# A change to a kernel

A Trainium2 kernel in Tile. Each change is traced through the code before it is run; then its result is given, and at the end why.

## The inputs

From the reference program:

~~~python
D_MODEL = 1024
BATCH = 1
SEQ = 256
DEPTH = 1
NSA_HEADS = 8
NSA_GROUPS = 2
NSA_HPG = NSA_HEADS // NSA_GROUPS
HEAD_DIM = 64
NSA_DIM = NSA_HEADS * HEAD_DIM
NSA_KV_DIM = NSA_GROUPS * HEAD_DIM
CMP_BLOCK = 32
CMP_STRIDE = 16
CMP_HIDDEN = 256
SEL_BLOCK = 64
SEL_TOPN = 16
WINDOW = 512
Q_BLOCK = 128
SEL_Q_BLOCK = 32
FORCE_BONUS = 1.0e4
ATTN_SCALE = HEAD_DIM ** -0.5
RWKV_HEADS = 8
RWKV_HEAD_DIM = 64
RWKV_DIM = RWKV_HEADS * RWKV_HEAD_DIM
LORA_W = 64
LORA_A = 64
LORA_G = 128
RWKV_GN_EPS = 64e-5
N_BUCKETS = 32
MAX_DISTANCE = 128
PEER_HEADS = 8
N_KEYS = 128
N_EXPERTS = N_KEYS * N_KEYS
PEER_KEY_DIM = 128
PEER_HALF = PEER_KEY_DIM // 2
PEER_TOPK = 16
PEER_TOKEN_BLOCK = 128
ALPHA = (2.0 * DEPTH) ** 0.25
BETA = (8.0 * DEPTH) ** -0.25
LN_EPS = 1e-5
NEG = -1e30
RWKV_COLS = 3 * RWKV_DIM + LORA_W + LORA_A + LORA_G
IN_SIZES = (NSA_DIM,) + (NSA_KV_DIM,) * 6 + (3 * NSA_HEADS, RWKV_COLS, 2 * D_MODEL)
D_IN = int(sum(IN_SIZES))
~~~

The reference program's inputs, by name, type and shape:

~~~text
x: float32 [1, 256, 1024]
ln_in_g: float32 [1024]
ln_in_b: float32 [1024]
rel_bias: float32 [32, 8]
w_in: float32 [1, 1024, 5144]
token_mu: float32 [1, 1792]
cmp_pos: float32 [1, 2, 32, 64]
cmp_w1: float32 [1, 2, 2048, 256]
cmp_b1: float32 [1, 2, 256]
cmp_w2: float32 [1, 2, 256, 64]
cmp_b2: float32 [1, 2, 64]
rwkv_w0: float32 [1, 512]
rwkv_w2: float32 [1, 64, 512]
rwkv_a0: float32 [1, 512]
rwkv_a2: float32 [1, 64, 512]
rwkv_g2: float32 [1, 128, 512]
rwkv_k_k: float32 [1, 512]
rwkv_k_a: float32 [1, 512]
rwkv_r_k: float32 [1, 8, 64]
rwkv_lnx_g: float32 [1, 512]
rwkv_lnx_b: float32 [1, 512]
w_o_nsa: float32 [1, 512, 1024]
w_o_rwkv: float32 [1, 512, 1024]
w_out: float32 [1, 1024, 1024]
ln_mix_g: float32 [1, 1024]
ln_mix_b: float32 [1, 1024]
peer_w_query: float32 [1, 1024, 1024]
peer_sub_keys: float32 [1, 8, 2, 128, 64]
peer_u: float32 [1, 16384, 1024]
peer_v: float32 [1, 16384, 1024]
ln_ffn_g: float32 [1, 1024]
ln_ffn_b: float32 [1, 1024]
~~~

## The kernel

This version passes the check below. Parts that the changes do not touch are left out, as marked.

~~~python
import math
from contextlib import ExitStack
import numpy as np
import concourse.bass as bass
import concourse.tile as tile
from concourse import mybir
from concourse._compat import with_exitstack
F32 = mybir.dt.float32
F32R = mybir.dt.float32r
BF16 = mybir.dt.bfloat16
I32 = mybir.dt.int32
U8 = mybir.dt.uint8
U32 = mybir.dt.uint32
AF = mybir.ActivationFunctionType
OP = mybir.AluOpType
AX = mybir.AxisListType
S, D, P = 256, 1024, 128
NT = S // P
KD = D // P
NP = 4
D_IN = 5144
ALPHA = 2.0 ** 0.25
LN_EPS = 1e-5
GN_EPS = 64e-5
NEG = -1e30
DEC = -math.exp(-0.5)
GC0 = 0.044715
GC1 = math.sqrt(2.0 / math.pi)
LEVELS = 7
NG, NT2 = 7, 4
AHEAD = 2
SIDE0, SIDE1 = 5.95, 1.8
N1 = 100
US = 76
HC, AHEADC = 5, 4
LAG = 5
RET1 = [124, 133, 141, 152, 162, 167, 181]
VB, VH, VL, SPENT = 4, 2, 2, 1
# ... lines 39 to 42 left out
C_LO, C_G, C_K, C_R, C_V, C_KC, C_VC, C_Q, C_KS, C_KW, C_MG = 0, 1, 2, 6, 10, 14, 15, 16, 20, 21, 22
N_CH = 38
PRM = ["w0", "a0", "k_k", "k_a", "lnx_g", "lnx_b", "r_k"]
CA = [("ident", 128), ("prm", 44), ("lnT", 32), ("iota", 128)]
CBK = [("bones", 128), ("cen", 128), ("lora", 512), ("g2", 512)]
CBF = [("lvl", LEVELS * 128), ("scan1", NP * 129)]
CC0 = [("flip", 128), ("pos", 32), ("cw2", 256), ("rbd", 32), ("sum4", 32)]
CCK = [("cm31", 1), ("gsel", 8), ("CB", 256)]
CD = [("sk", 1024)]
PACKS = [("ca", CA), ("cb", CBK), ("cbf", CBF), ("cc0", CC0), ("cc", CCK), ("cd", CD)]
def _tables():
# ... lines 54 to 69 left out
    c["sum4"] = np.tile(np.eye(32, dtype=np.float32), (4, 1))
    c["iota"] = np.tile(np.arange(P, dtype=np.float32), (P, 1))
    return c
def _buckets(d):
    d = np.maximum(d, 0)
    large = 16 + (np.log(np.maximum(d, 1).astype(np.float32) / np.float32(16))
                  / np.float32(math.log(128 / 16)) * np.float32(16)).astype(np.int32)
    return np.where(d < 16, d, np.minimum(large, 31))
def layout(inp):
# ... lines 79 to 132 left out
    s_, t_ = np.arange(P)[:, None], np.arange(P)[None, :]
# ... lines 134 to 139 left out
    o["neg1"] = np.tile(np.where(d >= 0, 0.0, NEG).astype(np.float32), (8, 1))
# ... lines 141 to 152 left out
def body(ctx: ExitStack, tc: tile.TileContext, I: dict, out: bass.AP, dbg=None, mark=lambda n: None):
    nc = tc.nc
    V, A, G, T, SY = nc.vector, nc.scalar, nc.gpsimd, nc.tensor, nc.sync
    def pool(stack, name, side):
        return stack.enter_context(tc.tile_pool(name=name, bufs=1, side=side, reuse_waits="tile"))
# ... lines 158 to 161 left out
    ps = ctx.enter_context(tc.tile_pool(name="psum", bufs=1, space=bass.MemoryType.PSUM))
    dr = ctx.enter_context(tc.tile_pool(name="dram", bufs=1, space=bass.MemoryType.DRAM))
    PSB = {"A": 2, "B": 3, "C": 2, "D": 1}
    def psum(shape, name, tag="C"):
        return ps.tile(shape, F32, name=name, tag=tag, bufs=PSB[tag])
    def gblk(shape, name, dt=F32):
        return bk.tile(shape, dt, name=name, tag="g", bufs=NG)
    def tmp(shape, name, bufs=2, dt=F32):
        return sb.tile(shape, dt, name=name, tag="t_" + name, bufs=bufs)
    def ktmp(shape, name, bufs=2):
        return kp.tile(shape, F32, name=name, tag="t_" + name, bufs=bufs)
    def bcast(ap, shape):
        return ap.to_broadcast(shape)
    def t2(shape, name, dt=F32):
        return sb.tile(shape, dt, name=name, tag="t2", bufs=NT2)
    def rt(shape, name):
        return sb.tile(shape, F32, name=name, tag="r_" + name)
    xs = []
    for ti in range(NT):
        x = sb.tile([P, D], F32, name="x", tag="t4", bufs=2)
        (SY, A)[ti].dma_start(x, I["x"][ti * P:(ti + 1) * P, :])
        xs.append(x)
    cs = {}
    def load_pack(name):
        items = dict(PACKS)[name]
        w = sum(n for _, n in items) + (256 if name == "cbf" else 0)
        if name == "cc0":
            t = sb.tile([P, w], F32, name=name, tag="t4", bufs=2)
        else:
            t = gblk([P, w], name) if name == "cbf" else {"ca": kp, "cd": bk}.get(name, cp).tile([P, w], F32, name=name)
        SY.dma_start(t, I[name])
        if name == "cbf":
            r = t
            t = cp.tile([P, w - 256], BF16, name="masks")
            A.activation(t, r[:, 0:w - 256], AF.Copy)
            amask = cp.tile([P, 256], U8, name="amask")
# ... lines 198 to 211 left out
    pr = {n: prm[:, 14 + 4 * i:18 + 4 * i] for i, n in enumerate(PRM)}
    b2k = prm[:, 42:43]
    lnT = cs["lnT"].rearrange("p (a k) -> p a k", a=4)
    def ln_params(i):
        t = gblk([P, 2, D], "lnp")
        SY.dma_start(t, bass.AP(tensor=I["ln"].tensor, offset=I["ln"].offset + 2 * i * D,
                                ap=[[0, P], [D, 2], [1, D]]))
        return t
    res, last = {}, {}
    def ln_stats(xin, mv):
        st = ktmp([P, 2, 6], "lnst")
        xv = xin.rearrange("p (c f) -> p c f", c=2)
        for c in range(2):
            V.bn_stats(st[:, c, :], xv[:, c, :])
        V.bn_aggr(mv, st)
    def layer_norm(xin, o):
        mv = ktmp([P, 2], "lnmv")
        ln_stats(xin, mv)
        rs = ktmp([P, 1], "lnrs")
        V.tensor_scalar(rs, mv[:, 1:2], LN_EPS, None, op0=OP.add)
        last["sqrt"] = A.activation(rs, rs, AF.Sqrt)
        V.reciprocal(rs, rs)
        V.tensor_scalar(o, xin, mv[:, 0:1], rs, op0=OP.subtract, op1=OP.mult)
    def copy(i, o, s):
        A.activation(o, s, AF.Copy)
    def transpose_to(dst, src, n, name, tag="C"):
        for k0 in range(0, n, 4):
            m = min(4, n - k0)
            p = psum([P, 4, P], name, tag)
            for k in range(m):
                T.transpose(p[:, k, :], src(k0 + k), ident)
            copy(k0 // 4, dst[:, k0:k0 + m, :], p[:, :m, :])
    def ln_transpose(xn, dst, li):
        for k0 in range(0, KD, 4):
            p = psum([P, 4, P], "pt")
            for k in range(4):
                T.transpose(p[:, k, :], xn[:, (k0 + k) * P:(k0 + k + 1) * P], ident)
            for k in range(4):
                g_, b_ = lnT[:, li, k0 + k:k0 + k + 1], lnT[:, li + 1, k0 + k:k0 + k + 1]
                if k0:
                    V.tensor_scalar(dst[:, k0 + k, :], p[:, k, :], g_, b_, op0=OP.mult, op1=OP.add)
                else:
                    A.activation(dst[:, k0 + k, :], p[:, k, :], AF.Identity, scale=g_, bias=b_)
    mark('ln_in')
    def split(hl, w, eng, hi=None):
        if hi is V:
            V.tensor_copy(hl[0], w)
        else:
            last["hi"] = A.activation(hl[0], w, AF.Copy)
        last["lo", eng] = ins = eng.tensor_tensor(hl[1], w, hl[0].bitcast(F32), op=OP.subtract)
        return ins
    def split_chunk(w, eng, hi_eng=None):
        hl = gblk([P, 2, KD, P], "hl", F32R)
        split((hl[:, 0], hl[:, 1]), w, eng, hi_eng)
        return hl[:, 0], hl[:, 1]
    hs = []
    hd_ = dr.tile([NT, P, D], F32, name="hd")
    for ti in range(NT):
# ... lines 270 to 275 left out
        h = kp.tile([P, D], F32, name=f"h{ti}", tag=f"h{ti}")
# ... lines 277 to 281 left out
    h32 = [sb.tile([P, KD, P], F32, name="h32", tag="t4", bufs=2) for _ in range(NT)]
    for n, (k0, ti) in enumerate(((0, 0), (0, 1), (4, 0), (4, 1))):
# ... lines 284 to 296 left out
    def section(n):
        cur[0] = n
        mark(n)
    def tick():
        for n, g in list(streams):
            mark(n)
            if next(g, streams) is streams:
                streams.remove((n, g))
        mark(cur[0])
    def proj_chunk(p, hi, lo):
        for k in range(KD):
            T.matmul(p, hi[:, k, :], hTh[:, k, :], start=k == 0, stop=False)
            T.matmul(p, hi[:, k, :], hTl[:, k, :], start=False, stop=False)
            T.matmul(p, lo[:, k, :], hTh[:, k, :], start=False, stop=k == KD - 1)
    def proj_pair(j, eng):
        if j < 2:
            wa = wa_pre[j]
        else:
            wa = gblk([P, 2, KD, P], "wa")
            SY.dma_start(wa, I["wa"][j])
        p = psum([P, 2, S], "pp", "A")
        for c in range(2):
            proj_chunk(p[:, c, :], *(split_chunk(wa[:, c], eng[c]) if j else hl_pre[c]))
            tick()
        return p
    section('proj_rw')
    LOG = sb.tile([P, 2, S], F32, name="LOG", tag="LOG")
    KRV = [[sb.tile([P, 4, P], F32, name=f"{n}{ti}", tag=f"{n}{ti}") for n in ("KT", "RT", "VT")]
           for ti in range(NT)]
    for j in range(7):
# ... lines 327 to 332 left out
        z = sb.tile([P, 2, S + 1], F32, name="z", tag=f"r_Tm{j % 2}")
        V.memset(z[:, :, 0:1], 0.0)
        A.activation(z[:, :, 1:], p, AF.Copy)
        d = sb.tile([P, 2, S], F32, name="zd", tag=f"r_Mm{j % 2}")
# ... lines 337 to 348 left out
    ASB = [cp.tile([P, 4, 2, 2, P], F32, name=f"ASB{g}") for g in range(2)]
    for g in range(2):
        G.memset(ASB[g].rearrange("p a b c d -> p (a b c d)"), 0.0)
    AR = cp.tile([P, 4, 2, P], F32, name="AR")
    hp0 = cp.tile([P, 14], F32, name="hp0")
# ... lines 354 to 358 left out
    def c4(ap, n=P):
        return bcast(ap[:, :, None], [P, 4, n])
    def by_channel(ti, o, i, name):
        if ti:
            for c in range(4):
                A.activation(o[:, c, :], i[:, c, :], AF.Copy, scale=pr[name][:, c:c + 1])
        else:
            V.tensor_mul(o, i, c4(pr[name]))
    def square(ti, o, i):
        if ti:
            A.activation(o, i, AF.Square)
        else:
            V.tensor_mul(o, i, i)
    def head_sums(src):
        p = psum([P, 8], "hs", "B")
        for c in range(4):
            T.matmul(p[:, 2 * c:2 * c + 2], src[:, c, :], bones[:, 0:P:64], start=True, stop=True)
        return p
    def head_spread(ti, r8, w):
        w4 = w.rearrange("p c (h d) -> p c h d", h=2)
        r4 = bcast(r8.rearrange("p (c h) -> p c h", h=2)[:, :, :, None], [P, 4, 2, 64])
        if ti:
            A.activation(w4, r4, AF.Copy)
        else:
            V.tensor_copy(w4, r4)
        p = psum([P, 4, P], "hb", "B")
        for c in range(4):
            T.transpose(p[:, c, :], w[:, c, :], ident)
        return p
    def rwkv(ti, st_prev):
# ... lines 389 to 413 left out
        L = rt([P, 4, 129], "L")
# ... lines 415 to 434 left out
        sq = sb.tile([P, 4, P], F32, name="sq", tag="r_Usb")
# ... lines 436 to 448 left out
        V.scalar_tensor_tensor(k2, k2, 1.0, K, op0=OP.add, op1=OP.mult)
# ... lines 450 to 452 left out
        BK = sb.tile([P, 2, 4, P], F32, name="BK", tag="bk")
# ... lines 454 to 469 left out
        Vn = sb.tile([P, 4, P], F32, name="Vn", tag="r_aa")
# ... lines 471 to 479 left out
        heads = [[(2 * g + i // 2, i % 2) for i in range(4)] for g in range(2)]
# ... lines 481 to 492 left out
        def lvl(l):
            return bcast(cs["lvl"][:, None, l * P:(l + 1) * P], [P, 4, P])
# ... lines 495 to 531 left out
        W = [sb.tile([P, 4, 64], F32, name=f"W{g}", tag=f"r_Z{g}") for g in range(2)]
# ... lines 533 to 561 left out
        if ti == 0:
            BKn = [sb.tile([P, 4, P], F32, name=f"BKn{q}", tag=f"r_Tm{q}") for q in range(2)]
# ... lines 564 to 570 left out
            st = cp.tile([P, 4, P], F32, name="state")
# ... lines 572 to 604 left out
    def rwkv0():
        for r in rwkv(0, None):
            res["rw"] = r
            yield
# ... lines 609 to 617 left out
    rb = cp.tile([32, 8], F32, name="rb")
# ... lines 619 to 621 left out
    oh2 = sb.tile([P, NT, 4, P], F32, name="oh2", tag="t4", bufs=2)
    SY.dma_start(oh2, I["oh2"])
    CB = cs["CB"].rearrange("p (t h n) -> p t h n", t=NT, h=8)
    rbd, pos = cs["rbd"], cs["pos"].rearrange("p (a b) -> p a b", a=2)
    cw2 = cs["cw2"].rearrange("p (a b c) -> p a b c", a=2, b=2)
    cb2 = cp.tile([P, 64], F32, name="cb2")
    SY.dma_start(cb2, bass.AP(tensor=I["cb2"].tensor, offset=I["cb2"].offset, ap=[[0, P], [1, 64]]))
    pb = psum([8, 512], "pb")
    T.matmul(pb, rb, oh1, start=True, stop=True)
    ext = t2([8, 512], "ext")
    V.tensor_add(ext, pb, neg1)
    extd = dr.tile([8, 512], F32, name="extd")
    G.dma_start(extd, ext)
    BH = cp.tile([P, 8, 256], F32, name="BH")
# ... lines 636 to 642 left out
    for ti in range(NT):
        pc = psum([P, 16, 8], "pcb")
# ... lines 645 to 648 left out
    def plain_pair(j, name, short=False):
        p = proj_pair(j, (G, G))
        t = t2([P, 2, S], name) if short else sb.tile([P, 2, S], F32, name=name, tag=name)
        copy(j, t, p)
        return t
    section('proj_nsa')
    CC = plain_pair(C_KC // 2, "CC", True)
    section('cmp')
    p4 = psum([P, 512], "pc1", "D")
    def cmp_in(kv):
        X = t2([P, 16, 2, 16], "X")
# ... lines 660 to 684 left out
    QT = []
# ... lines 686 to 691 left out
    for ti in range(NT):
# ... lines 693 to 695 left out
    KK = sb.tile([P, 2, 2, S], F32, name="KK", tag="KK")
# ... lines 697 to 705 left out
    VN = sb.tile([P, NT, 256], F32, name="VN", tag="VN")
    for ti in range(NT):
# ... lines 708 to 720 left out
    GTt = sb.tile([24, S], F32, name="GTt", tag="GTt")
    copy(0, GTt, p[0:24, :])
    load_pack("cd")
    sk = cs["sk"].rearrange("p (a b) -> p a b", a=8)
# ... lines 725 to 735 left out
    V.tensor_scalar(u2, u2, GC0, 1.0, op0=OP.mult, op1=OP.add)
    V.tensor_mul(u2, u2, u)
    A.activation(u2, u2, AF.Tanh, scale=GC1)
    V.scalar_tensor_tensor(u, u2, 1.0, u, op0=OP.add, op1=OP.mult)
# ... lines 740 to 742 left out
    HT = t2([P, 4, 32], "HT")
# ... lines 744 to 749 left out
    kcT = cp.tile([P, 2, 16], F32, name="kcT")
# ... lines 751 to 754 left out
    HV = t2([P, 2, 4, 32], "HV")
# ... lines 756 to 760 left out
    V.scalar_tensor_tensor(vt, pv, 0.5, cb2, op0=OP.mult, op1=OP.add)
    VC = cp.tile([P, 4, 2, 64], F32, name="VC")
# ... lines 763 to 766 left out
    ident8 = cp.tile([P, P], F32, name="ident8")
    A.activation(ident8, ident, AF.Copy, scale=8.0)
# ... lines 769 to 775 left out
        V.tensor_scalar(gt, gt, 0.5, 0.5, op0=OP.mult, op1=OP.add)
# ... lines 777 to 785 left out
        V.tensor_reduce(cmx, lc, axis=AX.X, op=OP.max)
        V.tensor_sub(lc, lc, bcast(cmx[:, :, None], [P, 8, 16]))
        A.activation(lc, lc, AF.Exp)
        V.tensor_reduce(cmx, lc, axis=AX.X, op=OP.add)
# ... lines 790 to 850 left out
    TG = [[(sb if ti else kp).tile([P, 8, P], F32, name=f"TG{ti}{q}", tag=f"TG1{q}" if ti else f"h{q}") for q in range(2)]
          for ti in range(NT)]
    def gates():
        section('gates')
        for j in range(8):
            p = proj_pair(C_MG // 2 + j, (G, V))
            for ti in range(NT):
                A.activation(TG[ti][j // 4][:, 2 * (j % 4):2 * (j % 4) + 2, :], p[:, :, ti * P:(ti + 1) * P], AF.Tanh, scale=0.5)
    def merge(ti, y):
        def load(name, n):
            r = []
            for q in range(2):
                t = gblk([P, 2, D], name)
                SY.dma_start(t, I[name][:, 4 * n + 2 * q:4 * n + 2 * q + 2, :])
                r.append(t)
            return r
        wo = load("wo", 0)
        yield
        mT = sb.tile([P, 8, P], F32, name="mT", tag="t4", bufs=2)
        for side in range(2):
            ys = y(side)
            nxt = load("wout" if side else "wo", 1 - side)
            for jg in range(2):
                p = psum([P, 4, P], "pm")
                for j in range(4):
                    for c in range(4):
                        T.matmul(p[:, j, :], wo[c // 2][:, c % 2, (4 * jg + j) * P:(4 * jg + j + 1) * P],
                                 ys[:, c, :], start=c == 0, stop=c == 3)
                j4 = slice(4 * jg, 4 * jg + 4)
                m = t2([P, 4, P], "m2") if side else mT[:, j4, :]
                V.scalar_tensor_tensor(m, TG[ti][side][:, j4, :], 1.0, p, op0=OP.add, op1=OP.mult)
# ... lines 882 to 885 left out
        h = kp.tile([P, D], F32, name=f"h{ti}", tag=f"h{ti}")
        SY.dma_start(h, hd_[ti])
        A.activation(h, h, AF.Copy, scale=ALPHA)
        for n in range(2):
            if n == 0:
                nxt = load("wout", 1)
            p = psum([P, 512], "pm")
            for k in range(KD):
                last["wout"] = T.matmul(p, mT[:, k, :], wo[k // 4].rearrange("p a d -> p (a d)")[:, k % 4 * 512:k % 4 * 512 + 512],
                                        start=k == 0, stop=k == KD - 1)
            V.scalar_tensor_tensor(h[:, n * 512:(n + 1) * 512], p, 0.5, h[:, n * 512:(n + 1) * 512],
                                   op0=OP.mult, op1=OP.add)
# ... lines 898 to 901 left out
        yield h, lp
    def merged(ti, h, lp, xT):
        ln_transpose(h, xT, 2)
        for n, op in enumerate((OP.mult, OP.add)):
            (V if ti else G).tensor_tensor(h, h, lp[:, n, :], op=op)
        return h
    def tables(ti, p):
        f = {n: p.tile([P, 8, 16], U32 if n == "ID" else F32, name=f"{n}{ti}") for n in ("GATE", "ID", "I1", "I2", "H")}
        f["ti"] = ti
        return f
    wq = {}
    def load_queries(q):
        wq[q] = gblk([P, 2, KD, P], "wq")
        SY.dma_start(wq[q], I["wq"][:, 2 * q:2 * q + 2, :, :])
    def scores(p, xT, hd):
        pq = psum([P, P], "pr")
        for k in range(KD):
            T.matmul(pq, wq[hd // 2][:, hd % 2, k, :], xT[:, k, :], start=k == 0, stop=k == KD - 1)
        qs = p.tile([P, P], F32, name="qs", tag="qs", bufs=1)
        A.activation(qs, pq, AF.Copy)
        sc = p.tile([P, 2, P], F32, name="sc", tag="sc", bufs=2 if p is sb else 4)
        if hd % 2 == 0 and hd < 6:
            load_queries(hd // 2 + 1)
        for p_ in range(2):
            pc = psum([P, P], "pr")
            r = slice(64 * p_, 64 * p_ + 64)
            last["scores"] = T.matmul(pc, qs[r, :], sk[r, hd, :], start=True, stop=True)
            A.activation(sc[:, p_, :], pc, AF.Copy)
        return sc
    def top_experts(p, f, sc, hd):
        def rtmp(shape, name, bufs=2, dt=F32):
            return p.tile(shape, dt, name=name, tag="t_" + name, bufs=bufs)
        halves = hd == 0 and f["ti"] == 0
        tv = rtmp([P, 2, 16], "tv")
        tix = rtmp([P, 2, 16], "tix", 2, U32)
        top = rtmp([P, 16], "top")
        pos = rtmp([P, 2, 16], "posn", 2, U32)
        pf = rtmp([P, 2, 16], "pf")
        cf = rtmp([P, 136], "cand", 1)
        tf = rtmp([P, 2, 17], "tf")
        iota = cs["iota"][:, None, 0:17]
        def lookup(r, first, width, q):
            n = r.stop - r.start
            e = rtmp([P, 16, 17], "eq", 2 if p is sb else 1)[:, r, 0:width]
            V.tensor_tensor(e, bcast(pf[:, q, r, None], [P, n, width]), bcast(iota[:, :, 0:width], [P, n, width]),
                            op=OP.is_equal)
            V.tensor_mul(e, e, bcast(tf[:, q, None, first:first + width], [P, n, width]))
            V.tensor_reduce(f["I" + "12"[q]][:, hd, r], e, axis=AX.X, op=OP.add)
        def split_position(r):
            V.tensor_scalar(pos[:, 1, r], pos[:, 0, r], 7, None, op0=OP.bitwise_and)
            V.tensor_scalar(pos[:, 0, r], pos[:, 0, r], 3, None, op0=OP.logical_shift_right)
            V.tensor_copy(pf[:, :, r], pos[:, :, r])
        def index(r):
            return V.scalar_tensor_tensor(f["ID"][:, hd, r], f["I1"][:, hd, r], 128.0, f["I2"][:, hd, r],
                                          op0=OP.mult, op1=OP.add)
        s8, s16 = slice(0, 8), slice(8, 16)
        for q in range(2):
            V.max(tv[:, q, s8], sc[:, q, :])
            V.max_index(tix[:, q, s8], tv[:, q, s8], sc[:, q, :])
        if halves:
            c64 = cf[:, 0:64]
            c8 = c64.rearrange("p (a b) -> p a b", b=8)
            V.tensor_add(c8, bcast(tv[:, 0, s8, None], [P, 8, 8]), bcast(tv[:, 1, None, s8], [P, 8, 8]))
            V.tensor_copy(tf[:, :, 0:8], tix[:, :, s8])
            V.max(top[:, s8], c64)
            V.max_index(pos[:, 0, s8], top[:, s8], c64)
            split_position(s8)
            for q in range(2):
                lookup(s8, 0, 8, q)
            last["ret"] = index(s8)
        with tc.issue_after(last["ret"].ins) if halves else ExitStack():
            for q in range(2):
                V.match_replace(sc[:, q, :], tv[:, q, s8], sc[:, q, :], -3e38)
                V.max(tv[:, q, s16], sc[:, q, :])
                V.max_index(tix[:, q, s16], tv[:, q, s16], sc[:, q, :])
            V.tensor_scalar(cf[:, 0:16], tv[:, 1, :], tv[:, 0, 0:1], None, op0=OP.add)
            V.tensor_add(cf[:, 16:136].rearrange("p (a b) -> p a b", b=8), bcast(tv[:, 0, 1:16, None], [P, 15, 8]),
                         bcast(tv[:, 1, None, s8], [P, 15, 8]))
            V.tensor_copy(tf[:, 0, 1:17], tix[:, 0, :])
            V.tensor_copy(tf[:, 0, 0:1], tix[:, 0, 0:1])
            V.tensor_copy(tf[:, 1, 0:16], tix[:, 1, :])
            if not halves:
                V.max(top[:, s8], cf)
                V.max_index(pos[:, 0, s8], top[:, s8], cf)
            V.match_replace(cf, top[:, s8], cf, -3e38)
            V.max(top[:, s16], cf)
            V.max_index(pos[:, 0, s16], top[:, s16], cf)
            r = s16 if halves else slice(0, 16)
            split_position(r)
            m = rtmp([P, 16], "m8")
            V.tensor_scalar(m[:, r], pf[:, 0, r], 1.0, 8.0, op0=OP.is_equal, op1=OP.mult)
            V.tensor_add(pf[:, 1, r], pf[:, 1, r], m[:, r])
            lookup(r, 0, 17, 0)
            lookup(r, 0, 16, 1)
            ins = index(r)
            if halves:
                last["ret"] = ins
        nm = rtmp([P, 3], "nm")
        V.tensor_scalar(nm[:, 0:1], top[:, 0:1], -1.0, None, op0=OP.mult)
        A.activation(top, top, AF.Exp, bias=nm[:, 0:1], accum_out=nm[:, 1:2])
        V.reciprocal(nm[:, 2:3], nm[:, 1:2])
        V.tensor_scalar(f["GATE"][:, hd, :], top, nm[:, 2:3], 0.5, op0=OP.mult, op1=OP.mult)
    def gather(dst, table, f, hd, k):
        G.indirect_dma_start(out=dst, out_offset=None, in_=I[table],
                             in_offset=bass.IndirectOffsetOnAxis(ap=f["ID"][:, hd, k:k + 1], axis=0))
    def dot(f, hd, k, u, x2, eng, xT=None):
        o = f["H"][:, hd, k:k + 1]
        if eng is T:
            for q in range(2):
                p = psum([P, 4, P], "pu", "A")
                with tc.issue_after(last["scores"].ins) if f["ti"] or "pin" in last else ExitStack():
                    for j in range(4):
                        T.transpose(p[:, j, :], u[:, (4 * q + j) * P:(4 * q + j + 1) * P], ident)
                A.activation(u[:, 512 * q:512 * q + 512].rearrange("p (a b) -> p a b", a=4), p, AF.Copy)
            p = psum([P, P], "pu", "A")
            for j in range(KD):
                T.matmul(p, u[:, j * P:(j + 1) * P], xT[:, j, :], start=j == 0, stop=j == KD - 1)
            V.tensor_tensor_reduce(out=u[:, 0:P], in0=p, in1=ident, scale=1.0, scalar=0.0, op0=OP.mult,
                                   op1=OP.add, accum_out=o)
        elif eng is V:
            last["dot"] = V.tensor_tensor_reduce(out=u, in0=u, in1=x2, scale=1.0, scalar=0.0, op0=OP.mult,
                                                 op1=OP.add, accum_out=o)
        else:
            G.tensor_tensor(u, u, x2, op=OP.mult)
            A.activation(u, u, AF.Copy, accum_out=o)
    eng = {"V": V, "A": A, "G": G, "T": T}
    def u_slots(f, x2, xT, slots, pattern):
        us = {}
        for n in range(len(slots) + LAG):
            if n < len(slots):
                if n % 2 == 0:
                    u = gblk([P, 2, D], "u")
                us[n] = u[:, n % 2, :]
                gather(us[n], "u", f, *slots[n])
            m = n - LAG
            if m >= 0:
                dot(f, *slots[m], us.pop(m), x2, eng[pattern[m % len(pattern)]], xT)
            yield
    def gelu_gate(p, h, gate, n):
        a, c = (p.tile([P, 128], F32, name=m, tag="ge_" + m)[:, 0:n] for m in "ac")
        A.activation(a, h, AF.Square, scale=math.sqrt(GC0))
        V.scalar_tensor_tensor(a, a, 1.0, h, op0=OP.add, op1=OP.mult)
        A.activation(a, a, AF.Tanh, scale=GC1)
        V.tensor_mul(c, h, gate)
        V.scalar_tensor_tensor(c, a, 1.0, c, op0=OP.add, op1=OP.mult)
        return c
    def slot_major(p, f, n):
        fl = lambda t: t.rearrange("p a b -> p (a b)")[:, 0:n]
        val = gelu_gate(p, fl(f["H"]), fl(f["GATE"]), n)
        pt = psum([P, 3, P], "pr")
        for i, t in enumerate((fl(f["I1"]), fl(f["I2"]), val)):
            T.transpose(pt[0:n, i, :], t, ident)
        st = (lp_ if f["ti"] else p).tile([P, 3, P], F32, name=f"st{f['ti']}")
        if n < P:
            G.memset(st, 0.0)
        A.activation(st[0:n], pt[0:n], AF.Copy)
        return st
    def weights(p, tags, st, W, engs):
        neg = p.tile([P, P], F32, name="neg")
        A.activation(neg, st[:, 1], AF.Copy, scale=-1.0)
        for t0 in range(0, P, 4):
            tag, bufs = tags[t0 // 4 % len(tags)]
            ab = p.tile([P, 2, 4, P], F32, name="ab", tag=tag, bufs=bufs)
# ... lines 1065 to 1067 left out
                V.tensor_scalar(a4[:, q], cs["iota"], st[:, 0, t:t + 1], st[:, 2, t:t + 1],
                                op0=OP.is_equal, op1=OP.mult)
            e = engs[t0 // 4 % len(engs)]
            if e is V:
                V.tensor_tensor(b4, bcast(cs["iota"][:, None, :], [P, 4, P]),
                                bcast(st[:, 1, t0:t0 + 4, None], [P, 4, P]), op=OP.is_equal)
            for q in range(4):
                if e is G:
                    G.tensor_scalar(b4[:, q], cs["iota"], st[:, 1, t0 + q:t0 + q + 1], None, op0=OP.is_equal)
# ... lines 1077 to 1081 left out
            for q in range(4):
                T.matmul(pw[:, q], b4[:, q], a4[:, q], start=True, stop=True)
            A.activation(W[:, :, t0:t0 + 4], pw.rearrange("p t i -> p i t"), AF.Copy)
            yield
    def nsa_(ti):
        for r in nsa(ti):
            res[f"yn{ti}"] = r
            yield
    def mix1():
        a, b = rwkv(1, res["rw"][1]), nsa_(1)
        for n, _ in enumerate(range(100)):
            mark('rwkv1')
            r = next(a, None)
            if r is None:
                break
            res["rw"] = r
            mark('nsa1')
            if n % 3 == 0:
                next(b, None)
            yield
        for _ in b:
            yield
        mark('merge1')
        for r in merge(1, lambda side: res["rw"][0] if side else res["yn1"]):
            res[1] = r
            yield
            mark('merge1')
# ... lines 1109 to 1111 left out
    m0 = merge(0, lambda side: res["rw"][0] if side else res["yn0"])
    next(m0)
    while any(n == "nsa0" for n, _ in streams):
        tick()
    mark('merge0')
    next(m0)
    while streams:
        tick()
    mark('merge0')
    for r in m0:
        h0, lp0 = r or (None, None)
    xT0 = bk.tile([P, 8, P], F32, name="x2T0")
    xa = merged(0, h0, lp0, xT0)
    if dbg and dbg.ti == 0:
        dbg("x2", xa)
        if dbg.stop == "mix":
            return
    mark("ret0")
    f0 = tables(0, bk)
    load_queries(0)
    xd = dr.tile([P, D], F32, name="xd")
    SY.dma_start(xd, xa)
    def retrieve0(hd):
        mark("ret0")
        with tc.issue_after(last["ret"].ins) if hd else ExitStack():
            top_experts(sb, f0, scores(sb, xT0, hd), hd)
    retrieve0(0)
    def retrieve1(h):
        mark("ret1")
        sc1[h] = scores(lp_, xT1, h)
        if h < HC:
            top_experts(lp_, f1, sc1[h], h)
    side = mix1()
    after = (last["wout"], last["sqrt"])
    mark("exp0")
    for n, _ in enumerate(u_slots(f0, xa, xT0, [(hd, k) for hd in range(8) for k in range(16)], POOL0)):
        if n % 16 == AHEAD and n < 112:
            retrieve0(n // 16 + 1)
        if n >= SIDE0 and (n - SIDE0) % SIDE1 < 1 and side:
            with ExitStack() as st:
                for i in after:
                    st.enter_context(tc.issue_after(i.ins))
                st.enter_context(tc.issue_after(last["dot"].ins))
                if next(side, 0) == 0:
                    side = None
            after = ()
        if n == N1:
            assert side is None
            h1, lp1 = res[1]
            mixing.close()
            lp_ = pool(ctx, "late", "left")
            rp = pool(retrieving, "ret", "right")
            W0 = lp_.tile([P, P, P], F32, name="W0")
            f1 = tables(1, lp_)
            xT1 = rp.tile([P, 8, P], F32, name="x2T1")
            mark("merge1")
            xb = merged(1, h1, lp1, xT1)
            mark("ret1")
            load_queries(0)
            sc1 = {0: scores(lp_, xT1, 0)}
            top_experts(lp_, f1, sc1[0], 0)
            last["pin"] = True
        if n in RET1:
            retrieve1(RET1.index(n) + 1)
        mark("exp0")
    ENG0, ENG1 = ([eng[c] for c in s] for s in (BENG0, BENG1))
    mark("W0")
    st0 = slot_major(rp, f0, 128)
    build = weights(rp, [("ab", 3)], st0, W0, ENG0)
    mark("exp1")
    slots = [(hd, k) for hd in range(8) for k in range(16)]
    ub, pend = slots[:US], slots[US:]
    for n, _ in enumerate(u_slots(f1, xb, xT1, ub, POOL1)):
        mark("ret1")
        if P + n in RET1:
            retrieve1(RET1.index(P + n) + 1)
        mark("W0")
        if n % 2:
            next(build, None)
        mark("exp1")
    for _ in build:
        pass
    mark("W1")
    st1 = slot_major(rp, f1, US)
    retrieving.close()
    loading.close()
    vp = pool(ctx, "v", "right")
    W1 = vp.tile([P, P, P], F32, name="W1")
    Y1 = kp.tile([P, D], F32, name="Y1", tag="h0")
    A.activation(Y1, xb, AF.Copy, scale=ALPHA)
    def uv_gather(hd, k):
        mark("exp1")
        u, v = (lp_.tile([P, D], F32, name=n, tag="uv", bufs=4) for n in "uv")
        gather(u, "u", f1, hd, k)
        gather(v, "v", f1, hd, k)
        return hd, k, u, v
    def uv_weight(hd, k, u, v):
        mark("exp1")
        dot(f1, hd, k, u, xb, V)
        h, gate = f1["H"][:, hd, k:k + 1], f1["GATE"][:, hd, k:k + 1]
        t = lp_.tile([P, 4], F32, name="ht", tag="ht", bufs=4)
        a, b, c = (t[:, i:i + 1] for i in range(3))
        A.activation(a, h, AF.Square, scale=math.sqrt(GC0))
        A.activation(a, a, AF.Identity, scale=h, bias=h)
        A.activation(b, a, AF.Tanh, scale=GC1)
        A.activation(c, h, AF.Copy, scale=gate)
        A.activation(b, b, AF.Identity, scale=c, bias=c)
        return v, b
    def uv_add(v, b):
        mark("exp1")
        V.scalar_tensor_tensor(Y1, v, b, Y1, op0=OP.mult, op1=OP.add)
    flow, late = [None, None, None], list(range(HC, 8))
    def uv_step(phase):
        if phase == 0:
            h = pend[min(AHEADC, len(pend) - 1)][0] if pend else 0
            if h in late:
                mark("ret1")
                late.remove(h)
                top_experts(lp_, f1, sc1[h], h)
            flow[0] = uv_gather(*pend.pop(0)) if pend else None
        elif phase == 1:
            flow[1], flow[2] = flow[2] and uv_weight(*flow[2]), flow[0]
        elif flow[1]:
            uv_add(*flow[1])
            flow[1] = None
    due = {}
    def plan(n):
        for phase in range(3):
            due.setdefault(n + phase, []).append(phase)
    for n, _ in enumerate(weights(vp, [("v", VB), ("vh", VH), ("vl", VL)], st1, W1, ENG1)):
        if (n + 1) % UV0 < 1:
            plan(n)
# ... lines 1244 to 1249 left out
    def spent(W, k):
        return W[:, 8 * k:8 * k + 8].rearrange("p a b -> p (a b)")
    def row_block(c):
        free = [spent(W, k) for k in range(SPENT) for W in (W0, W1)] if c >= 8 * SPENT + 2 else []
        n = (c - 8 * SPENT) % (VB + len(free))
        return free[n] if n < len(free) else vp.tile([P, D], F32, name="v", tag="v", bufs=VB)
    for c in range(P):
        v = row_block(c)
        SY.dma_start(v, I["v"][c * P:(c + 1) * P, :])
        vh, vl = (vp.tile([P, D], F32R, name="v" + n, tag="v" + n, bufs=b) for n, b in (("h", VH), ("l", VL)))
        slot = (c + 1) % UV1 < 1
        low = split((vh, vl), v, G if slot else V)
        high = last["hi"]
        if c % 2 == 0:
            wh, wl = (vp.tile([P, 2, 2, P], F32R, name="w" + n, tag="w" + n, bufs=2) for n in "hl")
            for ti, W in enumerate((W0, W1)):
                split((wh[:, ti], wl[:, ti]), W[:, c:c + 2], V)
        def product(ti, w_, v_, c=c, first=(wh, vh), final=vl):
            for n in range(2):
                T.matmul(acc[ti][n], w_[:, ti, c % 2], v_[:, n * 512:(n + 1) * 512],
                         start=c == 0 and w_ is first[0] and v_ is first[1], stop=c == P - 1 and v_ is final)
        if c < P - 2:
            for parts in (((wh, vh), (wl, vh)), ((wh, vl),)):
# ... lines 1273 to 1277 left out
        if slot:
            plan(base + c)
        with tc.issue_after(low.ins), tc.issue_after(high.ins), tc.issue_after(last["lo", V].ins):
            for phase in sorted(due.pop(base + c, []), reverse=True):
                uv_step(phase)
        mark("V")
    for ti in range(NT):
# ... lines 1285 to 1300 left out
    for ti, x in enumerate((xa, Y1)):
# ... lines 1302 to 1306 left out
        rs = lp_.tile([P, 2], F32, name="rs", tag="ht", bufs=4)
# ... lines 1308 to 1311 left out
    for ti, x in enumerate((xa, Y1)):
# ... lines 1313 to 1325 left out
def kernel(**inputs):
# ... lines 1327 to 1331 left out
    for n, a in arrs.items():
        aps[n] = nc.dram_tensor(f"in_{n}_dram", a.shape, mybir.dt.from_np(a.dtype), kind="ExternalInput").ap()
        feeds[f"in_{n}_dram"] = np.ascontiguousarray(a)
    o = nc.dram_tensor("out_0_dram", (S, D), F32, kind="ExternalOutput").ap()
# ... lines 1336 to 1340 left out
~~~

## The check

Each version is built for the chip and then run in the instruction-level simulator with its race detector on. The run must end, and the outputs must be finite and agree with the reference within bounds. A version can fail by a data race, a semaphore race, a deadlock, NaN or inf, wrong values, a read of memory that it has not written, or a refusal by the build. The simulator fills memory that was never written with NaN and refuses most reads of bytes that still belong to an earlier tile. Tile gives a tile its slot at its first write; tiles of one tag take their slots in the order in which the code first writes them, while other ready work may be reordered; a deadlock over slots is found when the kernel is built.

## Change 1, to the kernel above

~~~diff
--- before.py
+++ after.py
@@ -32,9 +32,10 @@
 SIDE0, SIDE1 = 5.95, 1.8
 N1 = 100
 US = 76
-HC, AHEADC = 5, 4
+GROUPS = [[(0,), (1,), (2, 3), (4, 5), (6, 7)], [(0, 1), (2, 3), (4, 5), (6, 7)]]
+NOW1, AHEADC = 3, 4
 LAG = 5
-RET1 = [124, 133, 141, 152, 162, 167, 181]
+RET1 = [128, 146, 164]
 VB, VH, VL, SPENT = 4, 2, 2, 1
 BENG0, BENG1 = 'A', 'AGAGV'
 UV0, UV1 = 8, 2.6
@@ -913,94 +914,96 @@
     def load_queries(q):
         wq[q] = gblk([P, 2, KD, P], "wq")
         SY.dma_start(wq[q], I["wq"][:, 2 * q:2 * q + 2, :, :])
-    def scores(p, xT, hd):
-        pq = psum([P, P], "pr")
-        for k in range(KD):
-            T.matmul(pq, wq[hd // 2][:, hd % 2, k, :], xT[:, k, :], start=k == 0, stop=k == KD - 1)
-        qs = p.tile([P, P], F32, name="qs", tag="qs", bufs=1)
+    def scores(p, xT, heads):
+        n, h0 = len(heads), heads[0]
+        pq = psum([P, n, P], "pr")
+        for i, hd in enumerate(heads):
+            for k in range(KD):
+                T.matmul(pq[:, i], wq[hd // 2][:, hd % 2, k, :], xT[:, k, :], start=k == 0, stop=k == KD - 1)
+        qs = p.tile([P, 2, P], F32, name="qs", tag="t_eq" if p is sb else "qs", bufs=1)[:, 0:n]
         A.activation(qs, pq, AF.Copy)
-        sc = p.tile([P, 2, P], F32, name="sc", tag="sc", bufs=2 if p is sb else 4)
-        if hd % 2 == 0 and hd < 6:
-            load_queries(hd // 2 + 1)
-        for p_ in range(2):
-            pc = psum([P, P], "pr")
-            r = slice(64 * p_, 64 * p_ + 64)
-            last["scores"] = T.matmul(pc, qs[r, :], sk[r, hd, :], start=True, stop=True)
-            A.activation(sc[:, p_, :], pc, AF.Copy)
+        if (h0 + n) % 2 == 0 and h0 + n < 8:
+            load_queries((h0 + n) // 2)
+        sc = p.tile([P, 2, 2, P], F32, name="sc", tag="sc", bufs=1 if p is sb else 2)[:, :, 0:n]
+        for q in range(2):
+            pc, r = psum([P, n, P], "pr"), slice(64 * q, 64 * q + 64)
+            for i, hd in enumerate(heads):
+                last["scores"] = T.matmul(pc[:, i], qs[r, i, :], sk[r, hd, :], start=True, stop=True)
+            A.activation(sc[:, q], pc, AF.Copy)
         return sc
-    def top_experts(p, f, sc, hd):
-        def rtmp(shape, name, bufs=2, dt=F32):
-            return p.tile(shape, dt, name=name, tag="t_" + name, bufs=bufs)
-        halves = hd == 0 and f["ti"] == 0
-        tv = rtmp([P, 2, 16], "tv")
-        tix = rtmp([P, 2, 16], "tix", 2, U32)
-        top = rtmp([P, 16], "top")
-        pos = rtmp([P, 2, 16], "posn", 2, U32)
-        pf = rtmp([P, 2, 16], "pf")
-        cf = rtmp([P, 136], "cand", 1)
-        tf = rtmp([P, 2, 17], "tf")
-        iota = cs["iota"][:, None, 0:17]
-        def lookup(r, first, width, q):
-            n = r.stop - r.start
-            e = rtmp([P, 16, 17], "eq", 2 if p is sb else 1)[:, r, 0:width]
-            V.tensor_tensor(e, bcast(pf[:, q, r, None], [P, n, width]), bcast(iota[:, :, 0:width], [P, n, width]),
-                            op=OP.is_equal)
-            V.tensor_mul(e, e, bcast(tf[:, q, None, first:first + width], [P, n, width]))
-            V.tensor_reduce(f["I" + "12"[q]][:, hd, r], e, axis=AX.X, op=OP.add)
+    def top_experts(p, f, sc, heads):
+        n, h0 = len(heads), heads[0]
+        hs_ = slice(h0, h0 + n)
+        def rtmp(shape, name, dt=F32):
+            return p.tile([P, 2] + shape, dt, name=name, tag="t_" + name, bufs=1)[:, 0:n]
+        halves = h0 == 0 and f["ti"] == 0
+        tv, tix = rtmp([2, 16], "tv"), rtmp([2, 16], "tix", U32)
+        top, pos = rtmp([16], "top"), rtmp([2, 16], "posn", U32)
+        pf, tf = rtmp([2, 16], "pf"), rtmp([2, 16], "tf")
+        cf = rtmp([136], "cand")
+        def lookup(r, width, q):
+            m = r.stop - r.start
+            e = rtmp([16, 16], "eq")[:, :, r, 0:width]
+            V.tensor_tensor(e, bcast(pf[:, :, q, r, None], [P, n, m, width]),
+                            bcast(cs["iota"][:, None, None, 0:width], [P, n, m, width]), op=OP.is_equal)
+            V.tensor_mul(e, e, bcast(tf[:, :, q, None, 0:width], [P, n, m, width]))
+            V.tensor_reduce(f["I" + "12"[q]][:, hs_, r], e, axis=AX.X, op=OP.add)
         def split_position(r):
-            V.tensor_scalar(pos[:, 1, r], pos[:, 0, r], 7, None, op0=OP.bitwise_and)
-            V.tensor_scalar(pos[:, 0, r], pos[:, 0, r], 3, None, op0=OP.logical_shift_right)
-            V.tensor_copy(pf[:, :, r], pos[:, :, r])
+            V.tensor_scalar(pos[:, :, 1, r], pos[:, :, 0, r], 7, None, op0=OP.bitwise_and)
+            V.tensor_scalar(pos[:, :, 0, r], pos[:, :, 0, r], 3, None, op0=OP.logical_shift_right)
+            V.tensor_copy(pf[:, :, :, r], pos[:, :, :, r])
         def index(r):
-            return V.scalar_tensor_tensor(f["ID"][:, hd, r], f["I1"][:, hd, r], 128.0, f["I2"][:, hd, r],
+            return V.scalar_tensor_tensor(f["ID"][:, hs_, r], f["I1"][:, hs_, r], 128.0, f["I2"][:, hs_, r],
                                           op0=OP.mult, op1=OP.add)
         s8, s16 = slice(0, 8), slice(8, 16)
-        for q in range(2):
-            V.max(tv[:, q, s8], sc[:, q, :])
-            V.max_index(tix[:, q, s8], tv[:, q, s8], sc[:, q, :])
+        each = [(i, q) for i in range(n) for q in range(2)]
+        for i, q in each:
+            V.max(tv[:, i, q, s8], sc[:, q, i, :])
+            V.max_index(tix[:, i, q, s8], tv[:, i, q, s8], sc[:, q, i, :])
         if halves:
-            c64 = cf[:, 0:64]
+            c64 = cf[:, 0, 0:64]
             c8 = c64.rearrange("p (a b) -> p a b", b=8)
-            V.tensor_add(c8, bcast(tv[:, 0, s8, None], [P, 8, 8]), bcast(tv[:, 1, None, s8], [P, 8, 8]))
-            V.tensor_copy(tf[:, :, 0:8], tix[:, :, s8])
-            V.max(top[:, s8], c64)
-            V.max_index(pos[:, 0, s8], top[:, s8], c64)
+            V.tensor_add(c8, bcast(tv[:, 0, 0, s8, None], [P, 8, 8]), bcast(tv[:, 0, 1, None, s8], [P, 8, 8]))
+            V.tensor_copy(tf[:, :, :, s8], tix[:, :, :, s8])
+            V.max(top[:, 0, s8], c64)
+            V.max_index(pos[:, 0, 0, s8], top[:, 0, s8], c64)
             split_position(s8)
             for q in range(2):
-                lookup(s8, 0, 8, q)
+                lookup(s8, 8, q)
             last["ret"] = index(s8)
         with tc.issue_after(last["ret"].ins) if halves else ExitStack():
-            for q in range(2):
-                V.match_replace(sc[:, q, :], tv[:, q, s8], sc[:, q, :], -3e38)
-                V.max(tv[:, q, s16], sc[:, q, :])
-                V.max_index(tix[:, q, s16], tv[:, q, s16], sc[:, q, :])
-            V.tensor_scalar(cf[:, 0:16], tv[:, 1, :], tv[:, 0, 0:1], None, op0=OP.add)
-            V.tensor_add(cf[:, 16:136].rearrange("p (a b) -> p a b", b=8), bcast(tv[:, 0, 1:16, None], [P, 15, 8]),
-                         bcast(tv[:, 1, None, s8], [P, 15, 8]))
-            V.tensor_copy(tf[:, 0, 1:17], tix[:, 0, :])
-            V.tensor_copy(tf[:, 0, 0:1], tix[:, 0, 0:1])
-            V.tensor_copy(tf[:, 1, 0:16], tix[:, 1, :])
-            if not halves:
-                V.max(top[:, s8], cf)
-                V.max_index(pos[:, 0, s8], top[:, s8], cf)
-            V.match_replace(cf, top[:, s8], cf, -3e38)
-            V.max(top[:, s16], cf)
-            V.max_index(pos[:, 0, s16], top[:, s16], cf)
+            for i, q in each:
+                s = sc[:, q, i, :]
+                V.match_replace(s, tv[:, i, q, s8], s, -3e38)
+                V.max(tv[:, i, q, s16], s)
+                V.max_index(tix[:, i, q, s16], tv[:, i, q, s16], s)
+            V.tensor_add(cf[:, :, 0:16], tv[:, :, 1, :], bcast(tv[:, :, 0, 0:1], [P, n, 16]))
+            V.tensor_add(cf[:, :, 16:136].rearrange("p h (a b) -> p h a b", b=8),
+                         bcast(tv[:, :, 0, 1:16, None], [P, n, 15, 8]), bcast(tv[:, :, 1, None, s8], [P, n, 15, 8]))
+            V.tensor_copy(tf, tix)
+            for i in range(n):
+                c, t, at = cf[:, i], top[:, i], pos[:, i, 0]
+                if not halves:
+                    V.max(t[:, s8], c)
+                    V.max_index(at[:, s8], t[:, s8], c)
+                V.match_replace(c, t[:, s8], c, -3e38)
+                V.max(t[:, s16], c)
+                V.max_index(at[:, s16], t[:, s16], c)
             r = s16 if halves else slice(0, 16)
             split_position(r)
-            m = rtmp([P, 16], "m8")
-            V.tensor_scalar(m[:, r], pf[:, 0, r], 1.0, 8.0, op0=OP.is_equal, op1=OP.mult)
-            V.tensor_add(pf[:, 1, r], pf[:, 1, r], m[:, r])
-            lookup(r, 0, 17, 0)
-            lookup(r, 0, 16, 1)
-            ins = index(r)
-            if halves:
-                last["ret"] = ins
-        nm = rtmp([P, 3], "nm")
-        V.tensor_scalar(nm[:, 0:1], top[:, 0:1], -1.0, None, op0=OP.mult)
-        A.activation(top, top, AF.Exp, bias=nm[:, 0:1], accum_out=nm[:, 1:2])
-        V.reciprocal(nm[:, 2:3], nm[:, 1:2])
-        V.tensor_scalar(f["GATE"][:, hd, :], top, nm[:, 2:3], 0.5, op0=OP.mult, op1=OP.mult)
+            m = rtmp([16], "m8")[:, :, r]
+            V.tensor_scalar(m, pf[:, :, 0, r], 1.0, 8.0, op0=OP.is_equal, op1=OP.mult)
+            V.tensor_add(pf[:, :, 1, r], pf[:, :, 1, r], m)
+            V.tensor_scalar(pf[:, :, 0, r], pf[:, :, 0, r], -1.0, 0.0, op0=OP.add, op1=OP.max)
+            for q in range(2):
+                lookup(r, 16, q)
+            last["ret"] = index(r)
+        nm = rtmp([3], "nm")
+        V.tensor_scalar(nm[:, :, 0:1], top[:, :, 0:1], -1.0, None, op0=OP.mult)
+        for i in range(n):
+            A.activation(top[:, i], top[:, i], AF.Exp, bias=nm[:, i, 0:1], accum_out=nm[:, i, 1:2])
+        V.reciprocal(nm[:, :, 2:3], nm[:, :, 1:2])
+        V.scalar_tensor_tensor(f["GATE"][:, hs_, :], top, 0.5, bcast(nm[:, :, 2:3], [P, n, 16]), op0=OP.mult, op1=OP.mult)
     def gather(dst, table, f, hd, k):
         G.indirect_dma_start(out=dst, out_offset=None, in_=I[table],
                              in_offset=bass.IndirectOffsetOnAxis(ap=f["ID"][:, hd, k:k + 1], axis=0))
@@ -1131,22 +1134,23 @@
     load_queries(0)
     xd = dr.tile([P, D], F32, name="xd")
     SY.dma_start(xd, xa)
-    def retrieve0(hd):
+    def retrieve0(g):
         mark("ret0")
-        with tc.issue_after(last["ret"].ins) if hd else ExitStack():
-            top_experts(sb, f0, scores(sb, xT0, hd), hd)
+        with tc.issue_after(last["ret"].ins) if g else ExitStack():
+            top_experts(sb, f0, scores(sb, xT0, GROUPS[0][g]), GROUPS[0][g])
     retrieve0(0)
-    def retrieve1(h):
+    def retrieve1(g):
         mark("ret1")
-        sc1[h] = scores(lp_, xT1, h)
-        if h < HC:
-            top_experts(lp_, f1, sc1[h], h)
+        sc1[g] = scores(lp_, xT1, GROUPS[1][g])
+        if g < NOW1:
+            top_experts(lp_, f1, sc1[g], GROUPS[1][g])
     side = mix1()
+    RET0 = [16 * (g[0] - 1) + AHEAD for g in GROUPS[0][1:]]
     after = (last["wout"], last["sqrt"])
     mark("exp0")
     for n, _ in enumerate(u_slots(f0, xa, xT0, [(hd, k) for hd in range(8) for k in range(16)], POOL0)):
-        if n % 16 == AHEAD and n < 112:
-            retrieve0(n // 16 + 1)
+        if n in RET0:
+            retrieve0(RET0.index(n) + 1)
         if n >= SIDE0 and (n - SIDE0) % SIDE1 < 1 and side:
             with ExitStack() as st:
                 for i in after:
@@ -1168,8 +1172,8 @@
             xb = merged(1, h1, lp1, xT1)
             mark("ret1")
             load_queries(0)
-            sc1 = {0: scores(lp_, xT1, 0)}
-            top_experts(lp_, f1, sc1[0], 0)
+            sc1 = {}
+            retrieve1(0)
             last["pin"] = True
         if n in RET1:
             retrieve1(RET1.index(n) + 1)
@@ -1220,14 +1224,15 @@
     def uv_add(v, b):
         mark("exp1")
         V.scalar_tensor_tensor(Y1, v, b, Y1, op0=OP.mult, op1=OP.add)
-    flow, late = [None, None, None], list(range(HC, 8))
+    flow, late = [None, None, None], list(range(NOW1, len(GROUPS[1])))
     def uv_step(phase):
         if phase == 0:
             h = pend[min(AHEADC, len(pend) - 1)][0] if pend else 0
-            if h in late:
+            g = next(i for i, heads in enumerate(GROUPS[1]) if h in heads)
+            if g in late:
                 mark("ret1")
-                late.remove(h)
-                top_experts(lp_, f1, sc1[h], h)
+                late.remove(g)
+                top_experts(lp_, f1, sc1[g], GROUPS[1][g])
             flow[0] = uv_gather(*pend.pop(0)) if pend else None
         elif phase == 1:
             flow[1], flow[2] = flow[2] and uv_weight(*flow[2]), flow[0]
~~~

### Trace

1. The hunks, in order.
- Constants: heads are grouped in `GROUPS`; `NOW1 = 3`; `RET1 = [128, 146, 164]`.
- `scores`: handles n heads. `pq` and `pc` become PSUM `[P, n, P]`, tag "C". `qs` is `[P, 2, P]`, tag "t_eq" in `sb` and "qs" in `lp_`. `sc` is `[P, 2, 2, P]` with bufs 1 (`sb`) or 2 (`lp_`). The `load_queries` condition changes.
- `top_experts`: every `rtmp` tile gains a head dimension and has bufs 1. `tf` and `eq` narrow from 17 to 16 columns, with a new clamp on `pf`. `cf[:, :, 0:16]` and GATE use broadcasts. `last["ret"]` is always set.
- `retrieve0`, `retrieve1`, `RET0`: indexed by group.
- At `N1`: `retrieve1(0)` replaces the direct calls.
- `uv_step`: `late` holds groups.

2. Is each `wq[q]` loaded before use? Tile 0: group (0,) has h0+n = 1 and loads nothing; `wq[0]` comes from `load_queries(0)`. Group (1,) gives 2 and loads `wq[1]`; (2,3) gives 4 and loads `wq[2]`; (4,5) gives 6 and loads `wq[3]`; (6,7) gives 8 and loads nothing. Tile 1 loads 1, 2, 3 after groups 0, 1, 2. Every `wq[hd // 2]` is written one group ahead.

3. Does a `wq` tile, live in tag "g" (7 slots), starve `u_slots`? With `LAG = 5`, u tiles of slots n-5..n are live, at most 4 tiles of two slots each. One `wq` is normally live, two for a moment because the next load is written after `pq`'s matmuls. For tile 0, `wq[1]` lives from n=2 to 18, `wq[2]` from 18 to 50, `wq[3]` from 50 to 82. In the old code `wq[1]` was live from before n=0 to n=34, and `wq[2]` from 18 to 66, so two overlapped for long stretches. The new peak is no higher, including while `merge(1)` also takes "g" tiles.

4. Two accumulation groups in one PSUM bank. `pq` is 2×128 fp32 = 1 KiB, one bank. Head 0 runs k=0..7 with `start=k == 0`, then head 1 starts. The Trainium skill, "PSUM — Partial Sum Buffer", states that a first matmul clears the written-bits of the bank but not the data, and that matmuls complete in program order. Both groups write one tile, and `pq[:, 0]` is complete in code order before `pq[:, 1]` starts. If the scheduler interleaved them, head 0's sum would be overwritten. Head 1's inputs (`wq` same tile, `xT`) are ready with head 0's, and the heap takes the earlier-written first; the same page's bank tracking gives TensorE pairs queue order. The groups stay sequential.

5. Row tiles in `pc`. For q=0 both matmuls use partitions 0:64, for q=1 both use 64:128. Each q has its own `pc` tile, so different row tiles never share a bank while both tiles are live. Each matmul is `start=True, stop=True` on disjoint columns, and `A.activation(sc[:, q], pc, ...)` reads only the n written columns.

6. The shared tag "t_eq" in `sb`, bufs 1. `qs` is 256 floats; `eq` is 2×16×16 = 512 floats, 2 KiB. Order of first writes: `qs`(g), then `e` tiles of group g, then `qs`(g+1). `qs`(g) is released after the `pc` matmuls, which do not depend on `e`. `e` is released after its `tensor_reduce`. `qs`(g+1)'s copy on ScalarE waits for the last lookup of g, which is VectorE work written earlier. No cycle: the `pq` slot in "C" is held until that copy, and the lookups need no PSUM. In the halves case four `e` tiles come in sequence, each read to the end before the next. Both calls pass `bufs=1`.

7. `sc` slots. In `sb`, one slot: `sc`(g+1) waits for the `max_index` reads of g, all written earlier. In `lp_`, two slots: groups 0, 1, 2 are consumed at once (`g < NOW1`), group 3 is held until `uv_step`. At most one is held while another is written, so 2 suffice.

8. Index arithmetic. `cf` positions 0..15 are (a=0, b=0..15); position 16+8j+b is (a=j+1, b). `pos >> 3` gives 0, 1, or j+2. The old table `tf[:, 0, 0:17]` mapped 0→tix0, 1→tix0, j+2→tix[j+1]. New: `m` is taken from `pf == 1` first, then `max(pf - 1, 0)` maps 0→0, 1→0, 2→1, 16→15. Position 135: 135>>3 = 16 → a=15, b=7. Position 12: a=0, b=4+8 = 12. Width 16 covers both. In the halves path the first half uses `c64` with a = pos>>3 unclamped at width 8, and the clamp touches only `r = s16`. `cf[:, :, 0:16]` is the same fp32 sum; GATE is (top·0.5)·recip, equal up to an exact factor of 2.

9. Unwritten reads. The `rtmp` tiles and `qs` are sliced `[:, 0:n]`, `sc` is sliced `[:, :, 0:n]`. `tf[:, :, :, s8]` is written before the width-8 lookup; `V.tensor_copy(tf, tix)` follows the s16 `max_index` writes. `pf[..., r]` is read only on r. `sc[:, q, i, :]` is written for i < n. `nm[:, i, 1:2]` comes from `accum_out` for each i.

10. Operand shapes. `cf[:, :, 16:136]` rearranged, the `e` broadcasts and `pf[:, :, :, r]` have three free dimensions; the Trainium skill, "SBUF — State Buffer", describes the operand layout as 4-D. The `scalar_tensor_tensor` calls have two free dimensions. All inputs start at partition 0. A builder limit on three free dimensions for these calls is not shown; `head_spread` uses `[P, 4, 2, 64]` for a copy, and the encoding allows it.

11. Timing of retrieval against gathers. `RET0 = [2, 18, 50, 82]`. Head 1 is gathered from n=16 (written at 2), head 2 from 32 (18), head 4 from 64 (50), head 6 from 96 (82). Tile 1: group 0 at n=100. `u_slots` yields 133 times, so n=128 is met in the first loop; the second loop tests P+n, and n=0 gives 128 again. The suspicion: `retrieve1(1)` runs twice.

12. Following step 11. First loop n runs 0..132, so `128 in RET1` calls `retrieve1(1)`. Second loop n=0 gives `P + n = 128`, and `retrieve1(1)` is traced again. The old list had 124 and 133, which avoided 128..132. The second call recomputes `pq` from `wq[1]`, still in the dict. Tile releases a tile after all traced accessors, so `wq[1]` merely lives longer. `load_queries(2)` allocates a second `wq[2]`; the first is never read and is released after its write. ID, I1, I2 and GATE for heads 2, 3 are rewritten with the same values before their gathers at n=32. "g" then holds `wq[1]`, briefly `wq[2]`, and up to 4 u tiles: under 7. The repeat costs time only.

13. Remaining tile 1 order. n=18 retrieves (4,5), gathered from 64; n=36 scores (6,7). `pend` starts at slot 76, head 4. Group 3 is finished when `pend[4]` is head 6, four slots before its gather. `slot_major(rp, f1, 76)` reads heads 0..4 only. The loops that drain `pend` are partly left out.

14. Space. `sb`: `sc` 2 KiB and `eq` 2 KiB against 2 KiB and 2.1 KiB; `qs` tag gone; `cand` grows 0.5 KiB; net near zero. `lp_`: `sc` 4 KiB unchanged, `qs` +0.5, `eq` +1, `cand` +0.5, about 2 KiB. The total cannot be formed from the printed lines.

15. No fault is certain. The possible ones, in order met: a refusal for `lp_` space or an operand shape, then a slot cycle. The riskiest new access is `qs` sharing "t_eq" with `e`, closed by `V.tensor_reduce(f["I" + "12"[q]][:, hs_, r], e, ...)` preceding the next `scores` call. The version is expected to pass.

Verdict before the run: it passes the check (chance of passing: 70 in 100).

### Result

The version passed the check. It also gave the right result on a Trainium2 chip.

## Why change 1 passed

A near version failed with a data race:

~~~text
PsumBankConflict: PSUM bank conflict (core 0): PE WRITE(pr_2430) and the earlier PE WRITE(pr_2430) both use PSUM bank 4, partitions 0-31, and nothing orders them: the earlier instruction is PE instruction #1449 and engine PE is only synchronized with PE instructions through #1447. PSUM collision: two Tensor Engine matmuls from different row tiles (stationary operands at SBUF partitions 0 and 64, tiling mode 64x128) write the same PSUM bank quadrant (partitions 0-127 and 0-127) without ordering. The PE array runs different row tiles of one tiling mode concurrently; on trn2 this is NRT error 1004 (PSUM_COLLISION) at 4 or more fp32 columns per matmul and silently wrong sums at 1-2 columns.
[cut]
~~~

From that version to this one:

~~~diff
--- before.py
+++ after.py
@@ -925,11 +925,10 @@
         if (h0 + n) % 2 == 0 and h0 + n < 8:
             load_queries((h0 + n) // 2)
-        sc = p.tile([P, 4, P], F32, name="sc", tag="sc", bufs=1 if p is sb else 2)[:, 0:2 * n]
-        pc = psum([P, 2 * n, P], "pr")
-        for i, hd in enumerate(heads):
-            for q in range(2):
-                r = slice(64 * q, 64 * q + 64)
-                last["scores"] = T.matmul(pc[:, 2 * i + q], qs[r, i, :], sk[r, hd, :], start=True, stop=True)
-        A.activation(sc, pc, AF.Copy)
+        sc = p.tile([P, 2, 2, P], F32, name="sc", tag="sc", bufs=1 if p is sb else 2)[:, :, 0:n]
+        for q in range(2):
+            pc, r = psum([P, n, P], "pr"), slice(64 * q, 64 * q + 64)
+            for i, hd in enumerate(heads):
+                last["scores"] = T.matmul(pc[:, i], qs[r, i, :], sk[r, hd, :], start=True, stop=True)
+            A.activation(sc[:, q], pc, AF.Copy)
         return sc
     def top_experts(p, f, sc, heads):
@@ -960,6 +959,6 @@
         each = [(i, q) for i in range(n) for q in range(2)]
         for i, q in each:
-            V.max(tv[:, i, q, s8], sc[:, 2 * i + q, :])
-            V.max_index(tix[:, i, q, s8], tv[:, i, q, s8], sc[:, 2 * i + q, :])
+            V.max(tv[:, i, q, s8], sc[:, q, i, :])
+            V.max_index(tix[:, i, q, s8], tv[:, i, q, s8], sc[:, q, i, :])
         if halves:
             c64 = cf[:, 0, 0:64]
@@ -975,5 +974,5 @@
         with tc.issue_after(last["ret"].ins) if halves else ExitStack():
             for i, q in each:
-                s = sc[:, 2 * i + q, :]
+                s = sc[:, q, i, :]
                 V.match_replace(s, tv[:, i, q, s8], s, -3e38)
                 V.max(tv[:, i, q, s16], s)
~~~

The exposed place is the score matmul in `scores`. Its stationary operand `qs[r, i, :]`, with `r = slice(64 * q, 64 * q + 64)`, starts at partition 0 for q=0 and at partition 64 for q=1. These are two row tiles, and both write all 128 output partitions. The rule comes from the Trainium skill, "PSUM — Partial Sum Buffer", and the message agrees with it: different row tiles of one tiling mode must not write one bank and quadrant unless software orders them. Queue order does not suffice, because such matmuls overlap in the array.

The near version had one `pc = psum([P, 2 * n, P], "pr")`, at most 4×128×4 bytes = 2 KiB, one bank, written as `pc[:, 2 * i + q]` with q alternating. The message reports two PE writes to `pr_2430` in bank 4 with operands at partitions 0 and 64, which matches those two values of `r`.

This version has `pc, r = psum([P, n, P], "pr"), ...` inside `for q in range(2)`. Each tile takes writes from one row tile only, two live tiles have different banks, and a slot is reused only after `A.activation(sc[:, q], pc, AF.Copy)` has read it. The kernel before the change was protected the same way, by `pc = psum([P, P], "pr")` inside the `p_` loop.

The trace in hindsight. Step 5 decided it: "Each q has its own `pc` tile". Step 15 ranked the shared tag "t_eq" as riskiest instead; the near failure lay in `pc`.

Step 4 is false in "the same page's bank tracking gives TensorE pairs queue order": that skill page describes no such tracking for TensorE pairs, only that matmuls start and complete in program order. Its "heap takes the earlier-written first" was a guess. Step 8's "equal up to an exact factor of 2" is wrong as worded: both forms of GATE carry the 0.5, and halving is exact, so the values are the same. Step 10 leaned on `head_spread`; steps 13 and 14 rested on left-out lines.

The result settles the space in `lp_`, the operands with three free dimensions, the slot cycles, and that the repeated `retrieve1(1)` at 128 is harmless.

To carry over. When a change batches several matmul outputs into one PSUM tile, list the start partition of each stationary operand. Where matmuls from different row tiles of one tiling mode, here partitions 0 and 64, would write one PSUM bank and quadrant, give each row tile its own PSUM tile, or order them with a wait or an explicit drain.
